# A change to a kernel

A Trainium2 kernel in Tile. Each change is traced through the code before it is run; then its result is given, and at the end why.

## The inputs

From the reference program:

~~~python
D_MODEL = 1024
BATCH = 1
SEQ = 256
DEPTH = 1
MIX_WIDTH = D_MODEL
MOBA_HEAD_DIM = 64
MOBA_WIDTH = MIX_WIDTH // 2
MOBA_HEADS = MOBA_WIDTH // MOBA_HEAD_DIM
MOBA_BLOCK = 256
MOBA_TOPK = 3
MOBA_Q_CHUNK = 64
GDN_HEAD_DIM = 128
GDN_WIDTH = MIX_WIDTH - MOBA_WIDTH
GDN_HEADS = GDN_WIDTH // GDN_HEAD_DIM
GDN_CONV = 4
GDN_CHUNK = 64
N_GROUPS = 4
EXPERTS_PER_GROUP = 8
EXPERT_TOPK = 2
EXPERT_FF = D_MODEL // 4
RMS_EPS = 1e-6
IN_SPLITS = (MOBA_WIDTH, MOBA_WIDTH, MOBA_WIDTH, 3 * GDN_WIDTH, GDN_WIDTH, GDN_HEADS, GDN_HEADS)
IN_PROJ_WIDTH = 3 * MOBA_WIDTH + 4 * GDN_WIDTH + 2 * GDN_HEADS
GRID_W = 64
CTX_LEN = 256
HEAD_DIM = 64
A_HEADS = 8
A_KV_HEADS = 2
A_WINDOW = 128
A_BLOCK = 128
B_HEADS = 8
NA_MAX_KH = 8
NA_KW = 16
NA_ROW_BLOCK = 2
A_WIDTH = A_HEADS * HEAD_DIM
A_KV_WIDTH = A_KV_HEADS * HEAD_DIM
B_WIDTH = B_HEADS * HEAD_DIM
MIX_WIDTH_2 = A_WIDTH + B_WIDTH
IN_COLS = A_WIDTH + 2 * A_KV_WIDTH + 3 * B_WIDTH
N_MOD = 6
ROPE_BASE = 10000.0
EPS = 1e-6
def setup_inputs(seed=0):
    out = dict(first_inputs(seed))
    for name, value in second_inputs(seed + 1).items():
        if name != "x":
            out[name + "_2"] = value
    return out
def setup_inputs(seed=0):
    import zlib
    import numpy as np
    out = dict(_drawn_inputs(seed))
    spreads = {}
    factors = {'gdn_norm': 3.549,
     'final_norm': 2.919,
     'b_mod_2': 3.455,
     'norm1_g_2': 6.725,
     'qn_a_2': 8.0,
     'kn_a_2': 8.0,
     'sink_a_2': 8.0,
     'qn_b_2': 8.0,
     'kn_b_2': 8.0,
     'rpb_b_2': 25.646,
     'on_a_2': 13.955,
     'on_b_2': 19.901,
     'norm2_g_2': 3.933}
    for name, (base, spread) in spreads.items():
        noise = np.random.default_rng([zlib.crc32(name.encode()), seed]).standard_normal(out[name].shape)
        drawn = base * np.exp(spread * noise) if base else spread * noise
        out[name] = __import__('jax').numpy.asarray(drawn.astype(out[name].dtype))
    for name, factor in factors.items():
        out[name] = (out[name] * factor).astype(out[name].dtype)
    return out
~~~

## The kernel

This version passes the check below. Parts that the changes do not touch are left out, as marked.

~~~python
from contextlib import ExitStack
import numpy as np
import concourse.bass as bass
import concourse.tile as tile
from concourse import mybir
from concourse._compat import with_exitstack
F32 = mybir.dt.float32
F32R = mybir.dt.float32r
BF16 = mybir.dt.bfloat16
AF = mybir.ActivationFunctionType
ALU = mybir.AluOpType
AX = mybir.AxisListType
PSUM = bass.MemoryType.PSUM
P = 128
D = 1024
EPS = 1e-6
NEG = -1.0e30
C_ID, C_TRI = 0, 128
C_IO = 256
C_DN = C_IO + 32
C_SP = C_DN + 8
C_BM = C_SP + 1
C_SL = C_BM + 4
C_ROPE = C_SL + 2
C_CM = C_ROPE + 256
C_J = C_CM + 64
C_W = C_J + P
def constants():
# ... lines 29 to 40 left out
    for tt in range(2):
        t = tt * P + i
        for half, pos in ((0, t // 64), (1, t % 64)):
# ... lines 44 to 53 left out
    for n in range(7):
        b = 1 << n
        same = (i[:, None] // (2 * b)) == (i[None, :] // (2 * b))
        m = same & ((i[:, None] // b) % 2 == 1) & ((i[None, :] // b) % 2 == 0)
        l[:, n] = m if n else m.T
    e = i[:32, None, None] == 4 * np.arange(8)[None, :, None] + (i // 32)[None, None, :]
    return {"cst": c, "lvl": l.reshape(P, -1), "cst2": e.reshape(32, -1).astype(np.float32)}
@with_exitstack
def tile_kernel(ctx: ExitStack, tc: tile.TileContext, I, out, dbg=None):
    nc = tc.nc
    PE, ACT, DVE, POOL, SP = nc.tensor, nc.scalar, nc.vector, nc.gpsimd, nc.sync
    const = ctx.enter_context(tc.tile_pool(name="const", bufs=1))
    ring = ctx.enter_context(tc.tile_pool(name="ring", bufs=NRING))
    pers = ctx.enter_context(tc.tile_pool(name="pers", bufs=1))
    pso = ctx.enter_context(tc.tile_pool(name="pso", bufs=1, space=PSUM))
    S_ = {}
    def open_stage(name, psum):
        st = ExitStack()
        S_["act"] = st.enter_context(tc.tile_pool(name="act_" + name, bufs=1, reuse_waits="tile"))
        if psum:
            S_["ps"] = st.enter_context(tc.tile_pool(name="ps_" + name, bufs=1, space=PSUM, reuse_waits="tile"))
        S_["banks"] = psum
        S_["tmp"] = S_["act"]
        S_["junk"] = {"a": ("g2", G2), "c": ("jk", 2), "d": ("prb2", 3)}[name]
        return st
    def at(shape, tag, name, bufs=1, dt=F32):
        return S_["act"].tile(shape, dt, tag=tag, name=name, bufs=bufs)
    def open_part(name, psum):
        st = ExitStack()
        S_["tmp"] = st.enter_context(tc.tile_pool(name="tmp_" + name, bufs=1, reuse_waits="tile"))
        S_["ps"] = st.enter_context(tc.tile_pool(name="ps_" + name, bufs=1, space=PSUM, reuse_waits="tile"))
        S_["banks"] = psum
        return st
    def tmp_(shape, tag, name, bufs=1, dt=F32):
        return S_["tmp"].tile(shape, dt, tag=tag, name=name, bufs=bufs)
    def pt_(shape, tag, name):
        return S_["ps"].tile(shape, F32, tag=tag, name=name, bufs=S_["banks"][tag])
    def psm(shape, name, tag="sm"):
        return pso.tile(shape, F32, tag=tag, name=name)
    def dump(name, ap):
        if dbg and name in dbg:
            SP.dma_start(dbg[name], ap)
    nblk = [0]
    def load_block(src, name, extra=0):
        nblk[0] += 1
        if extra and nblk[0] % (NRING + extra) < extra:
            t = at([P, 2048], "rx", name, bufs=extra)
        else:
            t = ring.tile([P, 2048], F32, tag="blk", name=name)
        v = t.rearrange("p (a b) -> p a b", a=src.shape[1])
        SP.dma_start(v, src)
        return v
    def cols(w, c0, n=256):
        return w[:, c0:c0 + n].rearrange("(p k) c -> p k c", k=8)
    def rows(w, r0):
        return w[r0:r0 + 256].rearrange("(k p) c -> p k c", p=P)
    def split_w(v, name):
        hi = at(list(v.shape), "whi", name + "h", bufs=2, dt=F32R)
        lo = at(list(v.shape), "wlo", name + "l", bufs=2, dt=F32R)
        ACT.activation(hi, v, AF.Copy)
        DVE.tensor_tensor(lo, v, hi, op=ALU.subtract)
        return hi, lo
    def mm3(ps, lh, ll, rh, rl, start, stop):
        PE.matmul(ps, lhsT=lh, rhs=rh, start=start, stop=False)
        PE.matmul(ps, lhsT=lh, rhs=rl, start=False, stop=False)
        PE.matmul(ps, lhsT=ll, rhs=rh, start=False, stop=stop)
    def bc(ap, n):
        return ap[..., None].to_broadcast(list(ap.shape) + [n])
    def bcast_dma(dst, src, n):
        POOL.dma_start(dst, bass.AP(tensor=src.tensor, offset=src.offset, ap=[[0, P], [1, n]]))
    def rstd_of(ssq, n, mean, eps, name):
        v = tmp_([P, n], "rv", name + "v", bufs=4)
        DVE.tensor_scalar(v, ssq, mean, eps, op0=ALU.mult, op1=ALU.add)
        r = tmp_([P, n], "rs", name, bufs=4)
        S_["pow"] = POOL.tensor_tensor(r, v, mhalf[:, :n], op=ALU.pow)
        return r
    def row_rstd(src, name):
        ssq = tmp_([P, 2], "ssq", name + "q", bufs=2)
        tag, n_ = S_["junk"]
        j0 = tmp_([P, D], tag, "jk0", bufs=n_, dt=BF16)
        j1 = tmp_([P, D], tag, "jk1", bufs=n_, dt=BF16)
        ACT.activation(j0, src[:, 0], AF.Square, accum_out=ssq[:, 0:1])
        DVE.scalar_tensor_tensor(j1, src[:, 1], 1.0, src[:, 1], op0=ALU.mult, op1=ALU.mult, accum_out=ssq[:, 1:2])
        return rstd_of(ssq, 2, 1.0 / D, EPS, name)
    def diags(r, name):
        dg = tmp_([P, 2, P], "dg", name, bufs=2)
        for tt in range(2):
            DVE.tensor_scalar(dg[:, tt], ident, r[:, tt:tt + 1], None, op0=ALU.mult)
        return dg
    def scaled_T(src, dg, tag):
        for kp in range(4):
            pt = pt_([P, 2, 256], tag, "pt")
            for kk in range(2):
                for tt in range(2):
                    PE.matmul(pt[:, kk, tt * P:(tt + 1) * P], lhsT=src[:, tt, 2 * kp + kk::8], rhs=dg[:, tt] if dg is not None else ident,
                              start=True, stop=True)
            for kk in range(2):
                yield 2 * kp + kk, pt[:, kk]
    stage = open_stage("a", {"pj": 2, "rec": 3, "tr": 1})
    cst = const.tile([P, C_W], F32)
    ident = cst[:, C_ID:C_ID + P]
    tri = cst[:, C_TRI:C_TRI + P]
    cols_ = const.tile([P, 4, 8], F32)
    gA, gF, gN1, gN2 = (cols_[:, i] for i in range(4))
    lvl = at([P, 7, P], "lvl", "lvl", dt=BF16)
    x = pers.tile([P, 2, D], F32, tag="x", name="x")
    xv = I["x"][0].rearrange("(a p) d -> p a d", p=P)
    for tt in range(2):
        SP.dma_start(x[:, tt], xv[:, tt])
    SP.dma_start(cst, I["cst"])
    SP.dma_start(gA, I["attn_norm"][0].rearrange("(p k) -> p k", k=8))
    ones1 = const.tile([P, 1], F32)
    DVE.memset(ones1, 1.0)
    mhalf = const.tile([P, 16], F32)
    DVE.memset(mhalf, -0.5)
    identb = const.tile([P, P], BF16)
    maskn = const.tile([P, P], BF16)
    maskc = const.tile([P, P], BF16)
    DVE.tensor_copy(identb, ident)
    DVE.tensor_scalar(maskn, tri, -NEG, NEG, op0=ALU.mult, op1=ALU.add)
    r0 = row_rstd(x, "r0")
    early = S_["pow"].ins
    dg = diags(r0, "dg0")
    hth = at([P, 8, 256], "hth", "hth", dt=F32R)
    htl = at([P, 8, 256], "htl", "htl", dt=F32R)
    for k, p in scaled_T(x, dg, "rec"):
        ACT.activation(hth[:, k], p, AF.Copy, scale=gA[:, k:k + 1])
        DVE.scalar_tensor_tensor(htl[:, k], p, gA[:, k:k + 1], hth[:, k], op0=ALU.mult, op1=ALU.subtract)
    w_in = I["w_in"][0]
    with tc.issue_after(early):
        cw48 = at([48, P], "cw48", "cw48")
        POOL.dma_start(cw48, I["conv_w"][0].rearrange("i (c p) -> (i c) p", p=P))
        wgab = at([P, 8, 8], "wgab", "wgab")
        POOL.dma_start(wgab, cols(w_in, 3584, 8))
        agd = const.tile([P, 8], F32)
        bcast_dma(agd[:, 0:4], I["A_log"], 4)
# ... lines 190 to 193 left out
        c2t = pers.tile([P, 2, 8], F32, tag="c2t", name="c2t")
        POOL.dma_start(c2t[:, 0], I["c_2"][0].rearrange("(p k) -> p k", k=8))
        POOL.dma_start(c2t[:, 1], I["c_ctx_2"].rearrange("(p k) -> p k", k=8))
        bmc = pers.tile([P, 6, 8], F32, tag="bmc", name="bmc")
        POOL.dma_start(bmc, I["b_mod_2"][0].rearrange("(s p k) -> p s k", s=6, k=8))
        for i, nm in enumerate(("ffn_norm", "norm1_g_2", "norm2_g_2")):
            POOL.dma_start(cols_[:, 1 + i], I[nm][0].rearrange("(p k) -> p k", k=8))
    pc = pt_([P, 48], "tr", "pc")
    PE.transpose(pc, cw48, cst[:48, C_ID:C_ID + 48])
    cw = const.tile([P, 4, 12], F32)
    DVE.tensor_copy(cw.rearrange("p a b -> p (a b)"), pc)
    sc2t = pers.tile([P, 2, 8], F32, tag="sc2t", name="sc2t")
    ACT.activation(sc2t, c2t, AF.Exp, scale=-1.0)
    DVE.tensor_scalar(sc2t, sc2t, 1.0, None, op0=ALU.add)
    DVE.reciprocal(sc2t, sc2t)
    DVE.tensor_tensor(sc2t, sc2t, c2t, op=ALU.mult)
    sil = pers.tile([P, 8, 2, 16], F32, tag="sil", name="sil")
# ... lines 211 to 214 left out
    mod = pers.tile([P, 6, 8, 2], F32, tag="mod", name="mod")
    w_mod = I["w_mod_2"][0]
    def mod_steps():
        for n in range(6):
            part = at([P, D], "part", "part")
            for half in range(2):
                p = psm([P, 512], "pmod", "mo")
                wm = w_mod[:, n * D + half * 512:n * D + half * 512 + 512].rearrange("(p k) c -> p k c", k=8)
                for kk in range(2):
                    w = load_block(wm[:, 4 * kk:4 * kk + 4], "wmod")
                    for j in range(4):
                        PE.matmul(p[32 * j:32 * j + 32], lhsT=sil[:, 4 * kk + j].rearrange("p a b -> p (a b)"), rhs=w[:, j],
                                  start=kk == 0, stop=kk == 1)
                    if kk == 0:
                        yield
                ACT.activation(part[:, half * 512:half * 512 + 512], p, AF.Copy)
                if half == 0:
                    yield
            p = psm([P, 8, 2], "pcol", "mo")
            for k in range(8):
                PE.matmul(p[:, k], lhsT=part[:, k::8], rhs=cst[:, C_SL:C_SL + 2], start=True, stop=True)
            DVE.tensor_tensor(mod[:, n], p, bc(bmc[:, n], 2), op=ALU.add)
            if n in (1, 4):
                DVE.scalar_tensor_tensor(mod[:, n], mod[:, n], 1.0, bc((gN1, gN2)[n // 4], 2), op0=ALU.add, op1=ALU.mult)
            yield
    MODA = [0, 0, 1, 1, 2, 2, 2, 2, 2, 2, 2, 2, 2, 2]
    mods = mod_steps()
    def more_mod(n=1):
        for _ in range(n):
            next(mods, None)
    gT = {}
    def proj_T(c0, name):
        hi, lo = split_w(load_block(cols(w_in, c0), name), name)
        for c in range(2):
            pp_ = pt_([P, 256], "pj", name + "p")
            cs = slice(c * P, (c + 1) * P)
            for k in range(8):
                mm3(pp_, hi[:, k, cs], lo[:, k, cs], hth[:, k], htl[:, k], k == 0, k == 7)
            yield c, pp_
        more_mod(MODA.pop(0))
    pss = psm([P, 2, 8], "pss")
    def gdn_proj(kind, base):
        for half in range(2):
            for c, pp_ in proj_T(1536 + (base + 2 * half) * P, f"w{kind}{half}"):
# ... lines 259 to 266 left out
                if c == 0:
                    gpair = at([P, 2, 256], "gv" if kind == "v" else "g2", f"g{kind}{half}", bufs=2 if kind == "v" else G2)
                o = gpair[:, c]
                DVE.scalar_tensor_tensor(o, th, 1.0, a, op0=ALU.add, op1=ALU.mult)
# ... lines 271 to 283 left out
    DVE.tensor_tensor(wgl, wgab, wgh, op=ALU.subtract)
# ... lines 285 to 290 left out
    for tt in range(2):
        PE.transpose(pg[:, tt], g8[:, tt * P:(tt + 1) * P], cst[:8, C_ID:C_ID + 8])
    expA = const.tile([P, 4], F32)
# ... lines 294 to 300 left out
    DVE.tensor_scalar(s, z, 2.0, None, op0=ALU.add)
    DVE.reciprocal(s, s)
    DVE.tensor_tensor(s, s, z, op=ALU.mult)
    DVE.tensor_tensor(s2, s, s, op=ALU.mult)
# ... lines 305 to 307 left out
    DVE.scalar_tensor_tensor(pp, pp, 1.0, s, op0=ALU.add, op1=ALU.mult)
    DVE.tensor_scalar(y, y, 0.0, None, op0=ALU.max)
    DVE.scalar_tensor_tensor(gg, pp, 2.0, y, op0=ALU.mult, op1=ALU.add)
    DVE.scalar_tensor_tensor(gg, gg, -1.0, expA[:, None, :].to_broadcast([P, 2, 4]), op0=ALU.mult, op1=ALU.mult)
    DVE.tensor_scalar(bt, bt, 1.0, None, op0=ALU.add)
# ... lines 313 to 336 left out
    BT, QT = {}, {}
    for h in range(4):
        pr = pt_([P, 256], "rec", "pr")
        for tt in range(2):
# ... lines 341 to 353 left out
    TW = {}
    for blk in range(2):
        bi = 2 * blk
        W = at([P, 4, P], "g2", f"W{blk}", bufs=G2)
        T = at([P, 4, P], "g2", f"T{blk}", bufs=G2)
# ... lines 359 to 366 left out
    for n in range(1, 7):
        for blk in range(2):
            T, W = TW[blk]
# ... lines 370 to 372 left out
            U = at([P, 4, P], "g2", "U", bufs=G2)
# ... lines 374 to 384 left out
    for tt in range(2):
# ... lines 386 to 390 left out
    py = pt_([P, 4, P], "rec", "py")
# ... lines 392 to 397 left out
    DVE.tensor_tensor(vt[1], vt[1], pb, op=ALU.subtract)
    py = pt_([P, 4, P], "rec", "py")
# ... lines 400 to 404 left out
    for tt in range(2):
# ... lines 406 to 419 left out
    DVE.tensor_tensor(c2, cc, cc, op=ALU.mult)
    DVE.tensor_tensor(c2, c2, oss, op=ALU.mult)
    ro = rstd_of(c2.rearrange("p a b -> p (a b)"), 8, 1.0 / P, EPS, "ro").rearrange("p (a b) -> p a b", a=2)
    DVE.scalar_tensor_tensor(cc, cc, 0.5, ro, op0=ALU.mult, op1=ALU.mult)
    def proj_tok(c0, name):
        hi, lo = split_w(load_block(cols(w_in, c0), name), name)
        p = pt_([P, 2, 256], "pj", name + "p")
        for tt in range(2):
            ts = slice(tt * P, (tt + 1) * P)
            for k in range(8):
                mm3(p[:, tt], hth[:, k, ts], htl[:, k, ts], hi[:, k], lo[:, k], k == 0, k == 7)
        more_mod(MODA.pop(0))
        return p
    zg = at([P, 2, 512], "e4", "zg", bufs=3)
    for half in range(2):
# ... lines 435 to 444 left out
        for half in range(2):
# ... lines 446 to 448 left out
    for half in range(2):
# ... lines 450 to 453 left out
    for tt in range(2):
# ... lines 455 to 457 left out
    for hp in range(2):
        pt = pt_([P, 2, 2, P], "tr", "pto")
        for hh in range(2):
            for tt in range(2):
# ... lines 462 to 465 left out
        DVE.tensor_tensor(mixl[:, ks], pv, mixh[:, ks], op=ALU.subtract)
    pm = pt_([P, P], "tr", "pm")
    PE.transpose(pm, tri, ident)
    DVE.tensor_scalar(maskc, pm, -NEG, NEG, op0=ALU.mult, op1=ALU.add)
    mst = at([P, 4, 3, 2, 2], "mst", "mst")
    for m in range(4):
        prs = []
        st = mst[:, m]
        for s_ in range(2):
            rs = slice(64 * s_, 64 * s_ + 64)
            sc = pt_([P, 3, P], "rec", "sc")
            PE.matmul(sc[:, 0], lhsT=mqT[rs, m, 0:P], rhs=mkT[rs, m, 0:P], start=True, stop=False)
            PE.matmul(sc[:, 0], lhsT=identb, rhs=maskc, start=False, stop=True)
            s12 = sc[:, 1:3].rearrange("p a b -> p (a b)")
            PE.matmul(s12, lhsT=mqT[rs, m, P:256], rhs=mkT[rs, m], start=True, stop=False)
            PE.matmul(sc[:, 2], lhsT=identb, rhs=maskc, start=False, stop=True)
            pr_ = at([P, 3, P], "g2", "prb", bufs=G2)
            for qt, (a, b) in enumerate(((0, 1), (1, 3))):
# ... lines 484 to 490 left out
        for s_ in range(2):
            rs = slice(64 * s_, 64 * s_ + 64)
            dgm = at([P, 2, P], "dg", "dgm", bufs=2)
            for qt in range(2):
                DVE.tensor_scalar(dgm[:, qt], ident, st[:, 2, s_, qt:qt + 1], None, op0=ALU.mult)
            pt = pt_([P, 3, P], ("tr", "rec")[s_], "ptp")
            for j in range(3):
                PE.matmul(pt[:, j], lhsT=prs[s_][:, j], rhs=dgm[:, min(j, 1)], start=True, stop=True)
            pT = at([P, 3, P], "g2", "pTs", bufs=G2)
            (DVE.tensor_copy if s_ else ACT.copy)(pT, pt)
            vs = slice((2 * m + s_) * 64, (2 * m + s_) * 64 + 64)
            PE.matmul(pe_[rs], lhsT=mv[:, 0, vs], rhs=pT[:, 0:2].rearrange("p a b -> p (a b)"), start=True, stop=False)
            PE.matmul(pe_[rs, P:256], lhsT=mv[:, 1, vs], rhs=pT[:, 2], start=False, stop=True)
        ACT.activation(mixh[:, m], pe_, AF.Copy)
        DVE.tensor_tensor(mixl[:, m], pe_, mixh[:, m], op=ALU.subtract)
    po2 = [pt_([P, 512], ("pj", "pj", "rec", "rec")[i], f"po{i}") for i in range(4)]
    for n_, kb in enumerate((2, 3, 0, 1)):
        hi, lo = split_w(load_block(rows(I["w_out"][0], kb * 256), f"wo{kb}"), f"wo{kb}")
        for kk in range(2):
            k = 2 * kb + kk
            for tt in range(2):
                for nh in range(2):
                    ns = slice(nh * 512, nh * 512 + 512)
                    ts = slice(tt * P, (tt + 1) * P)
                    mm3(po2[2 * tt + nh], mixh[:, k, ts], mixl[:, k, ts], hi[:, kk, ns], lo[:, kk, ns],
                        n_ == 0 and kk == 0, n_ == 3 and kk == 1)
    for tt in range(2):
        for nh in range(2):
# ... lines 519 to 524 left out
    stage = open_stage("c", None)
    part = open_part("c1", {"gu": 2, "y": 2, "tr": 1})
    wr = tmp_([P, 8, 36], "wr", "wr")
    ACT.dma_start(wr[:, :, 0:4], I["w_group"][0].rearrange("(p k) c -> p k c", k=8))
# ... lines 529 to 532 left out
    DVE.tensor_tensor(trisb, tri, ident, op=ALU.subtract)
# ... lines 534 to 536 left out
    pl = psm([P, 2, 36], "pl")
    for k, p in scaled_T(x, None, "gu"):
        if k % 2:
            DVE.tensor_scalar(hT[:, k], p, gF[:, k:k + 1], None, op0=ALU.mult)
        else:
            ACT.activation(hT[:, k], p, AF.Copy, scale=gF[:, k:k + 1])
    r1 = row_rstd(x, "r1")
    pl36 = psm([36, 256], "pl36")
    for k in range(8):
        PE.matmul(pl36, lhsT=wr[:, k], rhs=hT[:, k], start=k == 0, stop=k == 7)
# ... lines 547 to 549 left out
    for tt in range(2):
        PE.transpose(pl[:, tt], l36[:, tt * P:(tt + 1) * P], cst[:36, C_ID:C_ID + 36])
    ctr = [0]
    def sm(shape, name, dt=F32):
        ctr[0] += 1
        return tmp_(shape, f"{name}{ctr[0]}", name, dt=dt)
    L = sm([P, 2, 36], "L")
    for tt in range(2):
# ... lines 558 to 561 left out
    def first_max(v, n, dn, name):
        m = sm([P, 2], name + "m")
        DVE.tensor_reduce(m, v, axis=AX.X, op=ALU.max)
        e = sm([P, 2, n], name + "e")
        DVE.tensor_tensor(e, v, bc(m, n), op=ALU.is_equal)
        DVE.tensor_tensor(e, e, dn, op=ALU.mult)
        f = sm([P, 2], name + "f")
        DVE.tensor_reduce(f, e, axis=AX.X, op=ALU.max)
        o = sm([P, 2, n], name + "o")
        DVE.tensor_tensor(o, dn, bc(f, n), op=ALU.is_equal)
        return m, o
    gm, ohg = first_max(gl, 4, dn4, "g")
    ge = sm([P, 2, 4], "ge")
    DVE.tensor_tensor(ge, gl, bc(gm, 4), op=ALU.subtract)
    ACT.activation(ge, ge, AF.Exp)
    ig4 = sm([P, 2, 4, 8], "ig4")
    DVE.tensor_tensor(ig4, el, bc(ohg, 8), op=ALU.mult)
# ... lines 579 to 582 left out
    DVE.scalar_tensor_tensor(ig2, oh1, NEG, ig, op0=ALU.mult, op1=ALU.add)
    m2_, oh2 = first_max(ig2, 8, dn8, "t2")
    sel8 = sm([P, 2, 8], "sel8")
    DVE.tensor_tensor(sel8, oh1, oh2, op=ALU.add)
    sel = sm([P, 2, 4, 8], "sel")
    selb = sm([P, 2, 32], "selb", BF16)
    for tt in range(2):
        DVE.tensor_tensor(sel[:, tt], bc(ohg[:, tt], 8), sel8[:, tt][:, None, :].to_broadcast([P, 4, 8]), op=ALU.mult)
    sel = sel.rearrange("p a g e -> p a (g e)")
    DVE.tensor_copy(selb, sel)
    prk = psm([P, 2, 32], "prk")
    PE.matmul(prk[:, 0], lhsT=trisb, rhs=selb[:, 0], start=True, stop=True)
    PE.matmul(prk[:, 1], lhsT=onesb, rhs=selb[:, 0], start=True, stop=False)
    PE.matmul(prk[:, 1], lhsT=trisb, rhs=selb[:, 1], start=False, stop=True)
    rrp = at([P, 2, 32], "rrp", "rrp")
    DVE.scalar_tensor_tensor(rrp, prk, 1.0, sel, op0=ALU.add, op1=ALU.mult)
    pgr = sm([P, 2], "pgr")
    DVE.tensor_reduce(pgr, ge, axis=AX.X, op=ALU.add)
    e2 = sm([P, 2], "e2")
    DVE.tensor_tensor(e2, m2_, m1_, op=ALU.subtract)
    ACT.activation(e2, e2, AF.Exp)
    den = sm([P, 2], "den")
    DVE.scalar_tensor_tensor(den, e2, 1.0, pgr, op0=ALU.add, op1=ALU.mult)
    DVE.reciprocal(den, den)
    wth = sm([P, 2, 8], "wth")
    DVE.tensor_tensor(wth, oh2, bc(e2, 8), op=ALU.mult)
    DVE.tensor_tensor(wth, wth, oh1, op=ALU.add)
    DVE.tensor_tensor(wth, wth, bc(den, 8), op=ALU.mult)
    comb = at([P, 2, 4, 8], "comb", "comb")
    for tt in range(2):
        DVE.tensor_tensor(comb[:, tt], bc(ohg[:, tt], 8), wth[:, tt][:, None, :].to_broadcast([P, 4, 8]), op=ALU.mult)
    comb = comb.rearrange("p a g e -> p a (g e)")
    ovm = sm([P, 2, 32], "ovm")
    DVE.tensor_scalar(ovm, rrp, 32.5, None, op0=ALU.is_gt)
    ovc = sm([P, 2, 32], "ovc")
    DVE.tensor_tensor(ovc, ovm, comb, op=ALU.mult)
    ovn = sm([P, 1], "ovn")
    DVE.tensor_reduce(ovn, ovm, axis=AX.XY, op=ALU.add)
    pov = psm([1, 1], "pov")
    PE.matmul(pov, lhsT=ovn, rhs=ones1, start=True, stop=True)
    ovi = sm([1, 1], "ovi", mybir.dt.int32)
    DVE.tensor_copy(ovi, pov)
    def wexp(w, e, k, name):
        return load_block(w[e // 8, e % 8].rearrange("(p k) c -> p k c", k=k), name, RX)
    wg_, wu_, wd_ = I["w_gate"][0], I["w_up"][0], I["w_down"][0]
    hs = tmp_([P, 2, D], "e8", "hs")
    hhi = at([P, 2, D], "hhi", "hhi", dt=F32R)
    hlo = at([P, 2, D], "hlo", "hlo", dt=F32R)
    S = at([P, 2, 32, 32], "S", "S", dt=F32R)
    io = cst[:, C_IO:C_IO + 32]
    for g in range(4):
        for tt in range(2):
            DVE.tensor_tensor(S[:, tt, 8 * g:8 * g + 8], io[:, None, :].to_broadcast([P, 8, 32]),
                              bc(rrp[:, tt, 8 * g:8 * g + 8], 32), op=ALU.is_equal)
    with tc.high_priority(offset=HP):
        for tt in range(2):
            DVE.tensor_scalar(hs[:, tt], x[:, tt], r1[:, tt:tt + 1], None, op0=ALU.mult)
            ACT.activation(hhi[:, tt], hs[:, tt], AF.Copy)
            DVE.tensor_tensor(hlo[:, tt], hs[:, tt], hhi[:, tt], op=ALU.subtract)
    S = S.rearrange("p a e s -> p a (e s)")
    kvw = {}
    first = [wexp(wg_, j, 8, "eg") for j in range(4)] + [wexp(wu_, j, 8, "eu") for j in range(4)] + [wexp(wd_, j, 2, "ed") for j in range(4)]
    nov = nc.values_load(ovi, min_val=0, max_val=512)
    with tc.If(nov > 0):
        with tc.For_i(0, 32, 1) as e:
            def wov(w, k):
                src = w.rearrange("g e (p k) c -> (g e) p k c", k=k)[bass.ds(e, 1)].rearrange("e p k c -> (e p) k c")
                v = tmp_([P, 2048], "ov", "ov", bufs=3).rearrange("p (a b) -> p a b", a=k)
                SP.dma_start(v, src)
                return v
            oc = tmp_([P, 2, 1], "oc", "oc")
            DVE.tensor_tensor(oc, ovc[:, :, bass.ds(e, 1)], r1[:, :, None], op=ALU.mult)
            wv = [wov(wg_, 8), wov(wu_, 8)]
            hids = []
            for tt in range(2):
                ts = slice(tt * P, (tt + 1) * P)
                pgu = pt_([P, 2, 256], "gu", "pgu")
                for half in range(2):
                    for k in range(8):
                        PE.matmul(pgu[:, half], lhsT=hT[:, k, ts], rhs=wv[half][:, k], start=k == 0, stop=k == 7)
                sg = tmp_([P, 256], "sg", "sg", bufs=2)
                ACT.activation(sg, pgu[:, 0], AF.Silu, scale=r1[:, tt:tt + 1])
                DVE.scalar_tensor_tensor(sg, sg, oc[:, tt], pgu[:, 1], op0=ALU.mult, op1=ALU.mult)
                pt = pt_([P, 2, P], "tr", "pth")
                for k2 in range(2):
                    PE.transpose(pt[:, k2], sg[:, k2::2], ident)
                hid = tmp_([P, 2, P], "hid", "hid", bufs=2)
                ACT.activation(hid, pt, AF.Copy)
                hids.append(hid)
            wd = wov(wd_, 2)
            for tt in range(2):
                for nh in range(2):
# ... lines 675 to 679 left out
    part.close()
    part = open_part("c2", {"gu": 2, "y": 2, "tr": 1, "cx": 1})
    def gather(g):
        xg = tmp_([P, 8, 256], "xg", f"xg{g}", bufs=2)
        for kp in range(4):
            p = pt_([P, 2, 256], "y", "pgat")
            for kk in range(2):
                k = 2 * kp + kk
                n = 0
                for tt in range(2):
                    for hx in (hhi, hlo):
                        PE.matmul(p[:, kk], lhsT=hx[:, tt, k::8], rhs=S[:, tt, g * 256:g * 256 + 256],
                                  start=n == 0, stop=n == 3)
                        n += 1
            for kk in range(2):
                k = 2 * kp + kk
                if kk:
                    DVE.tensor_scalar(xg[:, k], p[:, kk], gF[:, k:k + 1], None, op0=ALU.mult)
                else:
                    ACT.activation(xg[:, k], p[:, kk], AF.Copy, scale=gF[:, k:k + 1])
        return xg
    xg = gather(0)
    combh = at([P, 2, 32], "combh", "combh", dt=F32R)
    combl = at([P, 2, 32], "combl", "combl", dt=F32R)
    DVE.tensor_copy(combh, comb)
    DVE.tensor_tensor(combl, comb, combh, op=ALU.subtract)
    pcw = psm([P, 8, 4], "pcw")
    for u in range(8):
        n = 0
        for tt in range(2):
            for cx in (combh, combl):
                PE.matmul(pcw[:, u], lhsT=S[:, tt, u * P:(u + 1) * P], rhs=cx[:, tt, 4 * u:4 * u + 4],
                          start=n == 0, stop=n == 3)
                n += 1
# ... lines 714 to 716 left out
    DVE.tensor_reduce(cwt, cwm, axis=AX.X, op=ALU.add)
    prt = psm([32, 256], "prt")
    for tt in range(2):
# ... lines 720 to 722 left out
    ST = at([P, 8, 256], "ST", "ST", dt=F32R)
    for u in range(8):
        p = psm([P, 256], "pst")
        PE.matmul(p, lhsT=esel[:, u * P:(u + 1) * P], rhs=rrT, start=True, stop=True)
        DVE.tensor_scalar(ST[:, u], p, cst[:, C_SP:C_SP + 1], None, op0=ALU.is_equal)
    gq64 = pers.tile([P, 4, 64], F32, tag="gq64", name="gq64")
    for i, nm in enumerate(("qn_a_2", "kn_a_2", "qn_b_2", "kn_b_2")):
        bcast_dma(gq64[:, i], I[nm], 64)
    gcol = pers.tile([P, 4], F32, tag="gcol", name="gcol")
# ... lines 732 to 737 left out
    def head_norm(p, nh, dst, name):
        src = p.rearrange("p t (n d) -> p t n d", d=64)
        sq = tmp_([P, 2, nh, 64], "hsq", "hsq", bufs=2)
        ACT.activation(sq, src, AF.Square)
        ss = tmp_([P, 2, nh], "hss", "hss", bufs=4)
        DVE.tensor_reduce(ss, sq, axis=AX.X, op=ALU.add)
        r = rstd_of(ss.rearrange("p a b -> p (a b)"), 2 * nh, 1.0 / 64, EPS, name).rearrange("p (a b) -> p a b", a=2)
        DVE.tensor_tensor(dst, src, bc(r, 64), op=ALU.mult)
    rope = cst[:, C_ROPE:C_ROPE + 256].rearrange("p (t s c) -> p t s c", t=2, s=2)
    def do_rope(src, nh, i, dst):
        t2 = tmp_([P, 2, nh, 64], "hsq", "rt2", bufs=2)
        cosg, sing = rgt[:, i, :, 0], rgt[:, i, :, 1]
        for h in range(2):
            for b in range(2):
                o, i_ = 32 * h + 16 * b, 32 * h + 16 * (1 - b)
                DVE.tensor_tensor(t2[:, :, :, o:o + 16], src[:, :, :, i_:i_ + 16],
                                  sing[:, :, None, o:o + 16].to_broadcast([P, 2, nh, 16]), op=ALU.mult)
        DVE.tensor_tensor(dst, src, cosg[:, :, None, :].to_broadcast([P, 2, nh, 64]), op=ALU.mult)
        DVE.tensor_tensor(dst, dst, t2, op=ALU.add)
    def kv_a(p, s, tag):
        DVE.tensor_copy(va[s], p[:, :, P:256])
        kn_ = tmp_([P, 2, 2, 64], "qn_", "kn_", bufs=2)
        head_norm(p[:, :, 0:P], 2, kn_, "rka")
        if s == 0:
            kr = tmp_([P, 2, 2, 64], "qn_", "kr", bufs=2)
            do_rope(kn_, 2, 1, kr)
            kn_ = kr
        kd = tmp_([P, 2, 2, 2, 64], "kd", "kd")
        for tt in range(2):
            DVE.tensor_copy(kd[:, tt], kn_[:, tt][:, :, None, :].to_broadcast([P, 2, 2, 64]))
        pt = pt_([P, 2, 256], tag, "pka")
        for kvh in range(2):
            for tt in range(2):
                PE.transpose(pt[:, kvh, tt * P:(tt + 1) * P], kd[:, tt, kvh].rearrange("p a b -> p (a b)"), ident)
        if s == 0:
            ACT.activation(kTa[s], pt, AF.Copy)
        else:
            ACT.activation(kTa[s], pt, AF.Copy, scale=gcol[:, 1:2])
    def qk_heads(p, half, dst, gi, tag, rope_=False):
        n_ = tmp_([P, 2, 4, 64], "qn_", "qn_", bufs=2)
        head_norm(p, 4, n_, "rq")
        if rope_:
            n2 = tmp_([P, 2, 4, 64], "qn_", "qr_", bufs=2)
            do_rope(n_, 4, 0, n2)
            n_ = n2
        pt = pt_([P, 2, 256], tag, "pqk")
        for tt in range(2):
            for m in range(2):
                PE.transpose(pt[:, m, tt * P:(tt + 1) * P], n_[:, tt, 2 * m:2 * m + 2].rearrange("p a b -> p (a b)"), ident)
        if rope_:
            ACT.activation(dst[:, 2 * half:2 * half + 2], pt, AF.Copy)
        else:
            ACT.activation(dst[:, 2 * half:2 * half + 2], pt, AF.Copy, scale=gcol[:, gi:gi + 1])
    kTa, kTb, va, vb = [None] * 2, [None] * 2, [None] * 2, [None] * 2
    def kv_tiles(s, make):
        kTa[s] = make([P, 2, 256], f"kTa{s}")
        kTb[s] = make([P, 4, 256], f"kTb{s}")
        va[s] = make([P, 2, P], f"va{s}")
        vb[s] = make([P, 2, 512], f"vb{s}")
    kvc = ctx.enter_context(tc.tile_pool(name="kvc", bufs=1, side="right", reuse_waits="tile"))
    kv_tiles(1, lambda shape, nm: kvc.tile(shape, F32, tag=nm, name=nm))
    w_in2 = I["w_in_2"][0]
    for u in range(8):
        if u % 2 == 0 and u:
            xg = gather(u // 2)
        gw = first[:4] if u == 0 else [wexp(wg_, 4 * u + j, 8, "eg") for j in range(4)]
        uw = first[4:8] if u == 0 else [wexp(wu_, 4 * u + j, 8, "eu") for j in range(4)]
        dw = first[8:] if u == 0 else [wexp(wd_, 4 * u + j, 2, "ed") for j in range(4)]
        if u == 7:
            for c0 in (512, 1280, 1536, 1792, 2048):
                kvw[c0] = load_block(cols(w_in2, c0), f"kv{c0}")
        pgu = pt_([P, 2, 256], "gu", "pgu")
        o = (u % 2) * P
        for half, ww in ((0, gw), (1, uw)):
            for k in range(8):
                for j in range(4):
                    PE.matmul(pgu[32 * j:32 * j + 32, half], lhsT=xg[:, k, o + 32 * j:o + 32 * j + 32], rhs=ww[j][:, k],
                              start=k == 0, stop=k == 7)
        sg = tmp_([P, 256], "sg", "sg", bufs=2)
        ACT.activation(sg, pgu[:, 0], AF.Silu)
        DVE.scalar_tensor_tensor(sg, sg, cwt[:, u:u + 1], pgu[:, 1], op0=ALU.mult, op1=ALU.mult)
        pt = pt_([P, 2, P], "tr", "pth")
        for k2 in range(2):
            PE.transpose(pt[:, k2], sg[:, k2::2], ident)
        hid = tmp_([P, 2, P], "hid", "hid", bufs=2)
        ACT.activation(hid, pt, AF.Copy)
        yh = tmp_([P, 2, 512], "yh", "yh", dt=F32R)
        yl = tmp_([P, 2, 512], "yl", "yl", dt=F32R)
        for nh in range(2):
            py = pt_([P, 512], "y", "pyd")
            for k2 in range(2):
                for j in range(4):
                    PE.matmul(py[32 * j:32 * j + 32], lhsT=hid[:, k2, 32 * j:32 * j + 32],
                              rhs=dw[j][:, k2, nh * 512:nh * 512 + 512], start=k2 == 0, stop=k2 == 1)
            ACT.activation(yh[:, nh], py, AF.Copy)
            DVE.tensor_tensor(yl[:, nh], py, yh[:, nh], op=ALU.subtract)
            for tt in range(2):
                p = psm([P, 512], "psc", ("sm", "mo")[tt])
                PE.matmul(p, lhsT=ST[:, u, tt * P:(tt + 1) * P], rhs=yh[:, nh], start=True, stop=False)
                PE.matmul(p, lhsT=ST[:, u, tt * P:(tt + 1) * P], rhs=yl[:, nh], start=False, stop=True)
                ns = slice(nh * 512, nh * 512 + 512)
                DVE.tensor_tensor(x[:, tt, ns], x[:, tt, ns], p, op=ALU.add)
        if u == 6:
            cx = tmp_([P, 2, D], "xg", "cx", bufs=2)
            for tt in range(2):
                SP.dma_start(cx[:, tt], I["ctx_2"][0][tt * P:(tt + 1) * P])
            dg = diags(row_rstd(cx, "rc"), "dgc")
            hcT = at([P, 8, 256], "hhi", "hcT")
            for k, p in scaled_T(cx, dg, "cx"):
                DVE.tensor_scalar(hcT[:, k], p, mod[:, 1, k, 1:2], mod[:, 0, k, 1:2], op0=ALU.mult, op1=ALU.add)
    def proj_ctx(c0, name):
        p = pt_([P, 2, 256], "cx", name + "p")
        for tt in range(2):
            for k in range(8):
                PE.matmul(p[:, tt], lhsT=hcT[:, k, tt * P:(tt + 1) * P], rhs=kvw[c0][:, k], start=k == 0, stop=k == 7)
        return p
    kv_a(proj_ctx(512, "cka"), 1, "tr")
    for half in range(2):
        qk_heads(proj_ctx(1280 + 256 * half, "ckb"), half, kTb[1], 3, "tr")
    for half in range(2):
        DVE.tensor_copy(vb[1][:, :, half * 256:half * 256 + 256], proj_ctx(1792 + 256 * half, "cvb"))
    part.close()
    stage.close()
    stage = open_stage("d", {"big": 4, "tr": 2})
    fB = at([P, D], "g1B", "fB")
    bcast_dma(fB, I["final_norm"], D)
    r2 = row_rstd(x, "r2")
    for tt in range(2):
        DVE.scalar_tensor_tensor(x[:, tt], x[:, tt], r2[:, tt:tt + 1], fB, op0=ALU.mult, op1=ALU.mult)
    dump("X", x)
    rgt = at([P, 2, 2, 2, 64], "rg", "rg")
    for i in range(2):
        for tt in range(2):
            DVE.tensor_tensor(rgt[:, i, tt, 0], rope[:, tt, 0], gq64[:, i], op=ALU.mult)
            rs_ = rope[:, tt, 1].rearrange("p (h b c) -> p h b c", h=2, b=2)
            ro_ = rgt[:, i, tt, 1].rearrange("p (h b c) -> p h b c", h=2, b=2)
            gsw = gq64[:, i].rearrange("p (h b c) -> p h b c", h=2, b=2)
            for b in range(2):
                DVE.tensor_tensor(ro_[:, :, b], rs_[:, :, b], gsw[:, :, 1 - b], op=ALU.mult)
    sinkB = at([P, 8], "sinkB", "sinkB")
    bcast_dma(sinkB, I["sink_a_2"], 8)
    nsink = at([P, 8], "nsink", "nsink")
    DVE.tensor_scalar(nsink, sinkB, -1.0, None, op0=ALU.mult)
    on8 = at([8, P], "on8", "on8")
    ACT.dma_start(on8[0:4], I["on_a_2"][0].rearrange("(m p) -> m p", p=P))
    ACT.dma_start(on8[4:8], I["on_b_2"][0].rearrange("(m p) -> m p", p=P))
    pon = psm([P, 8], "pon")
    PE.transpose(pon, on8, cst[:8, C_ID:C_ID + 8])
    onT = at([P, 8], "onT", "onT")
    DVE.tensor_copy(onT, pon)
    bias = at([P, 8, 6, 64], "bias", "bias")
    rpb = I["rpb_b_2"]
    for half, row0 in ((0, 5), (1, 4)):
        for h in range(8):
            SP.dma_start(bias[64 * half:64 * half + 64, h],
                           bass.AP(tensor=rpb.tensor, offset=rpb.offset + h * 465 + row0 * 31 - 48,
                                   ap=[[1, 64], [31, 6], [1, 64]]))
    def mod_T(src, name, g, sh):
        dg = diags(row_rstd(src, name), "dg" + name)
        hi = at([P, 8, 256], "hth", "hi" + name, dt=F32R)
        lo = at([P, 8, 256], "htl", "lo" + name, dt=F32R)
        for k, p in scaled_T(src, dg, "tr"):
            t = at([P, 256], "mt", "mt", bufs=3)
            DVE.tensor_scalar(t, p, g[:, k, 0:1], sh[:, k, 0:1], op0=ALU.mult, op1=ALU.add)
            ACT.activation(hi[:, k], t, AF.Copy)
            DVE.tensor_tensor(lo[:, k], t, hi[:, k], op=ALU.subtract)
        return hi, lo
    hth, htl = mod_T(x, "rl", mod[:, 1], mod[:, 0])
    def row_bc(col, tag, name):
        t = at([P, D], tag, name)
        v = t.rearrange("p (q k) -> p k q", k=8)
        for kb in range(2):
            p = pt_([P, 4, P], "big", "prb")
            for k in range(4):
                PE.matmul(p[:, k], lhsT=col[:, 4 * kb + k:4 * kb + k + 1].to_broadcast([P, P]), rhs=ident, start=True, stop=True)
            ACT.activation(v[:, 4 * kb:4 * kb + 4], p, AF.Copy)
        return t
    kv_tiles(0, lambda shape, nm: at(shape, nm, nm))
    qTa = at([P, 4, 256], "qTa", "qTa")
    qTb = at([P, 4, 256], "qTb", "qTb")
    def proj_lat(c0, name):
        hi, lo = split_w(kvw[c0] if c0 in kvw else load_block(cols(w_in2, c0), name), name)
        p = pt_([P, 2, 256], "big", name + "p")
        for tt in range(2):
            ts = slice(tt * P, (tt + 1) * P)
            for k in range(8):
                mm3(p[:, tt], hth[:, k, ts], htl[:, k, ts], hi[:, k], lo[:, k], k == 0, k == 7)
        return p
    kv_a(proj_lat(512, "lka"), 0, "tr")
    for half in range(2):
        qk_heads(proj_lat(1280 + 256 * half, "lkb"), half, kTb[0], 3, "tr")
    for half in range(2):
        DVE.tensor_copy(vb[0][:, :, half * 256:half * 256 + 256], proj_lat(1792 + 256 * half, "lvb"))
    for half in range(2):
        qk_heads(proj_lat(256 * half, "lqa"), half, qTa, 0, "tr", True)
    for half in range(2):
        qk_heads(proj_lat(768 + 256 * half, "lqb"), half, qTb, 2, "tr")
    g1B = row_bc(mod[:, 2, :, 0], "g1B", "g1B")
    cm = cst[:, C_CM:C_CM + 64]
    bf = bias.rearrange("p h r c -> p (h r) c")
# ... lines 938 to 941 left out
    for typ in range(2):
        qT_ = (qTa, qTb)[typ]
        for m in range(4):
            po_ = psm([P, 256], "po", "mo")
            for qt in range(2):
# ... lines 947 to 949 left out
                for s in (1, 0):
                    for s_ in range(2):
                        rs = slice(64 * s_, 64 * s_ + 64)
                        kk_ = kTa[s][rs, m // 2] if typ == 0 else kTb[s][rs, m]
                        PE.matmul(scs[s_][:, s], lhsT=qT_[rs, m, ts], rhs=kk_, start=True, stop=s == 1)
                prs = []
                for s_ in range(2):
                    h = 2 * m + s_
                    sc = scs[s_]
                    if typ == 0:
                        PE.matmul(sc[:, 0, (1 - qt) * P:(2 - qt) * P], lhsT=identb, rhs=(maskc, maskn)[qt], start=False, stop=True)
                    else:
                        PE.matmul(sc[:, 0], lhsT=cst[:, C_J:C_J + P],
                                  rhs=bias[:, h, 2 - 2 * qt:6 - 2 * qt].rearrange("p r c -> p (r c)"), start=False, stop=True)
                    DVE.tensor_reduce(t_[:, 0, s_:s_ + 1], sc, axis=AX.XY, op=ALU.max)
                if typ == 0:
                    DVE.scalar_tensor_tensor(t_[:, 0], t_[:, 0], -0.125, nsink[:, 2 * m:2 * m + 2], op0=ALU.mult, op1=ALU.min)
                    DVE.tensor_tensor(t_[:, 3], sinkB[:, 2 * m:2 * m + 2], t_[:, 0], op=ALU.add)
                    ACT.activation(t_[:, 3], t_[:, 3], AF.Exp)
                else:
                    DVE.tensor_scalar(t_[:, 0], t_[:, 0], -0.125, None, op0=ALU.mult)
                for s_ in range(2):
# ... lines 972 to 978 left out
                for s_ in range(2):
                    dgp = at([P, P], "dgp", "dgp", bufs=4)
                    POOL.tensor_scalar(dgp, ident, t_[:, 2, s_:s_ + 1], None, op0=ALU.mult)
                    pt = pt_([P, 4, P], "tr", "ptp")
                    pf = prs[s_].rearrange("p s (a b) -> p (s a) b", b=P)
                    for j in range(4):
                        PE.matmul(pt[:, j], lhsT=pf[:, j], rhs=dgp, start=True, stop=True)
                    pT = at([P, 4, P], "pT2", "pT2", bufs=4)
                    (DVE.tensor_copy if s_ else ACT.copy)(pT, pt)
                    pTs.append(pT)
                for j in range(4):
                    for s_ in range(2):
                        h = 2 * m + s_
                        if typ == 0:
                            v_ = va[j // 2][:, j % 2, (m // 2) * 64:(m // 2) * 64 + 64]
                        else:
                            v_ = vb[j // 2][:, j % 2, h * 64:h * 64 + 64]
                        PE.matmul(po_[64 * s_:64 * s_ + 64, ts], lhsT=v_, rhs=pTs[s_][:, j], start=j == 0, stop=j == 3)
            k = 4 * typ + m
# ... lines 998 to 1010 left out
    for typ in range(2):
        pq_ = [pt_([P, 512], "big", f"pq{i}") for i in range(4)]
        for kb in range(2 * typ, 2 * typ + 2):
            hi, lo = split_w(load_block(rows(w_out2, kb * 256), f"wq{kb}"), f"wq{kb}")
            for kk in range(2):
                k = 2 * kb + kk
# ... lines 1017 to 1021 left out
        for tt in range(2):
            for nh in range(2):
                ns = slice(nh * 512, nh * 512 + 512)
                rr = rab[:, 2 * typ + tt:2 * typ + tt + 1]
                if typ == 0:
                    ACT.activation(tmp[:, tt, ns], pq_[2 * tt + nh], AF.Copy, scale=rr)
                else:
                    DVE.scalar_tensor_tensor(tmp[:, tt, ns], pq_[2 * tt + nh], rr, tmp[:, tt, ns], op0=ALU.mult, op1=ALU.add)
                    DVE.tensor_tensor(tmp[:, tt, ns], tmp[:, tt, ns], g1B[:, ns], op=ALU.mult)
                    DVE.tensor_tensor(x[:, tt, ns], x[:, tt, ns], tmp[:, tt, ns], op=ALU.add)
    g2B = row_bc(mod[:, 5, :, 0], "qTa", "g2B")
    hth, htl = mod_T(x, "rf", mod[:, 4], mod[:, 3])
    pf_ = [pt_([P, 512], "big", f"pf{i}") for i in range(4)]
    def ffn_up(b):
        ps_ = []
        for nm, w in (("fg", I["w_gate_2"][0]), ("fu", I["w_up_2"][0])):
            hi, lo = split_w(load_block(cols(w, 256 * b), nm), nm)
            p = pt_([P, 2, 256], "tr", "p" + nm)
            for c in range(2):
# ... lines 1041 to 1046 left out
        DVE.tensor_tensor(sg, sg, ps_[1], op=ALU.mult)
# ... lines 1048 to 1050 left out
        DVE.tensor_tensor(fl, sg, fh, op=ALU.subtract)
        return fh, fl
    def ffn_down(b, fh, fl):
        dh, dl = split_w(load_block(rows(I["w_down_2"][0], 256 * b), "fd"), "fd")
        for c in range(2):
            for tt in range(2):
                for nh in range(2):
                    ns = slice(nh * 512, nh * 512 + 512)
                    ts = slice(tt * P, (tt + 1) * P)
                    mm3(pf_[2 * tt + nh], fh[:, c, ts], fl[:, c, ts], dh[:, c, ns], dl[:, c, ns],
                        b == 0 and c == 0, b == 10 and c == 1)
# ... lines 1062 to 1066 left out
    for tt in range(2):
# ... lines 1068 to 1073 left out
NRING = 8
RX = 4
G2 = 15
HP = 0
_INS = ['x', 'attn_norm', 'w_in', 'conv_w', 'A_log', 'dt_bias', 'gdn_norm', 'w_out', 'ffn_norm',
# ... lines 1079 to 1081 left out
_OUTS = [((1, 256, 1024), 'float32')]
def kernel(**inputs):
# ... lines 1084 to 1092 left out
    for name, value in given.items():
        a = _np.ascontiguousarray(value)
        arrays[f"in_{name}_dram"] = a
        args[name] = nc.dram_tensor(f"in_{name}_dram", a.shape, _mybir.dt.from_np(a.dtype), kind="ExternalInput").ap()
    shape, dtype = _OUTS[0]
    out = nc.dram_tensor("out_0_dram", shape, _mybir.dt.from_np(_np.dtype(dtype)), kind="ExternalOutput").ap()
# ... lines 1099 to 1103 left out
~~~

## The check

Each version is built for the chip and then run in the instruction-level simulator with its race detector on. The run must end, and the outputs must be finite and agree with the reference within bounds. A version can fail by a data race, a semaphore race, a deadlock, NaN or inf, wrong values, a read of memory that it has not written, or a refusal by the build. The simulator fills memory that was never written with NaN and refuses most reads of bytes that still belong to an earlier tile. Tile gives a tile its slot at its first write; tiles of one tag take their slots in the order in which the code first writes them, while other ready work may be reordered; a deadlock over slots is found when the kernel is built.

## Change 1, to the kernel above

~~~diff
--- before.py
+++ after.py
@@ -93,11 +93,9 @@
     def dump(name, ap):
         if dbg and name in dbg:
             SP.dma_start(dbg[name], ap)
-    nblk = [0]
-    def load_block(src, name, extra=0):
-        nblk[0] += 1
-        if extra and nblk[0] % (NRING + extra) < extra:
-            t = at([P, 2048], "rx", name, bufs=extra)
+    def load_block(src, name, extra=False):
+        if extra:
+            t = at([P, 2048], "rx", name, bufs=RX)
         else:
             t = ring.tile([P, 2048], F32, tag="blk", name=name)
         v = t.rearrange("p (a b) -> p a b", a=src.shape[1])
@@ -622,9 +620,11 @@
     PE.matmul(pov, lhsT=ovn, rhs=ones1, start=True, stop=True)
     ovi = sm([1, 1], "ovi", mybir.dt.int32)
     DVE.tensor_copy(ovi, pov)
+    wg_, wu_, wd_ = I["w_gate"][0], I["w_up"][0], I["w_down"][0]
+    nexp = [0]
     def wexp(w, e, k, name):
-        return load_block(w[e // 8, e % 8].rearrange("(p k) c -> p k c", k=k), name, RX)
-    wg_, wu_, wd_ = I["w_gate"][0], I["w_up"][0], I["w_down"][0]
+        nexp[0] += 1
+        return load_block(w[e // 8, e % 8].rearrange("(p k) c -> p k c", k=k), name, nexp[0] % (3 if e < 20 else 2) == 0)
     hs = tmp_([P, 2, D], "e8", "hs")
     hhi = at([P, 2, D], "hhi", "hhi", dt=F32R)
     hlo = at([P, 2, D], "hlo", "hlo", dt=F32R)
@@ -797,15 +797,44 @@
     kvc = ctx.enter_context(tc.tile_pool(name="kvc", bufs=1, side="right", reuse_waits="tile"))
     kv_tiles(1, lambda shape, nm: kvc.tile(shape, F32, tag=nm, name=nm))
     w_in2 = I["w_in_2"][0]
+    def ctx_norm():
+        cx = load_block(I["ctx_2"][0].rearrange("(a p) d -> p a d", p=P), "cx")
+        dg = diags(row_rstd(cx, "rc"), "dgc")
+        t = at([P, 8, 256], "hhi", "hcT")
+        for k, p in scaled_T(cx, dg, "cx"):
+            DVE.tensor_scalar(t[:, k], p, mod[:, 1, k, 1:2], mod[:, 0, k, 1:2], op0=ALU.mult, op1=ALU.add)
+        return t
+    def proj_ctx(c0, name):
+        p = pt_([P, 2, 256], "cx", name + "p")
+        for tt in range(2):
+            for k in range(8):
+                PE.matmul(p[:, tt], lhsT=hcT[:, k, tt * P:(tt + 1) * P], rhs=kvw[c0][:, k], start=k == 0, stop=k == 7)
+        return p
+    def ctx_heads():
+        kv_a(proj_ctx(512, "cka"), 1, "tr")
+        yield
+        for half in range(2):
+            qk_heads(proj_ctx(1280 + 256 * half, "ckb"), half, kTb[1], 3, "tr")
+            yield
+        for half in range(2):
+            DVE.tensor_copy(vb[1][:, :, half * 256:half * 256 + 256], proj_ctx(1792 + 256 * half, "cvb"))
+            yield
+    ctxh = ctx_heads()
     for u in range(8):
-        if u % 2 == 0 and u:
-            xg = gather(u // 2)
+        if u == 2:
+            xg = gather(1)
+        if u == 4:
+            xg, xg3 = gather(2), gather(3)
+            hcT = ctx_norm()
+        if u == 6:
+            xg = xg3
+        if u >= 5:
+            for c0 in ((512, 1280), (1536, 1792), (2048,))[u - 5]:
+                kvw[c0] = load_block(cols(w_in2, c0), f"kv{c0}")
+                next(ctxh)
         gw = first[:4] if u == 0 else [wexp(wg_, 4 * u + j, 8, "eg") for j in range(4)]
         uw = first[4:8] if u == 0 else [wexp(wu_, 4 * u + j, 8, "eu") for j in range(4)]
         dw = first[8:] if u == 0 else [wexp(wd_, 4 * u + j, 2, "ed") for j in range(4)]
-        if u == 7:
-            for c0 in (512, 1280, 1536, 1792, 2048):
-                kvw[c0] = load_block(cols(w_in2, c0), f"kv{c0}")
         pgu = pt_([P, 2, 256], "gu", "pgu")
         o = (u % 2) * P
         for half, ww in ((0, gw), (1, uw)):
@@ -837,25 +866,6 @@
                 PE.matmul(p, lhsT=ST[:, u, tt * P:(tt + 1) * P], rhs=yl[:, nh], start=False, stop=True)
                 ns = slice(nh * 512, nh * 512 + 512)
                 DVE.tensor_tensor(x[:, tt, ns], x[:, tt, ns], p, op=ALU.add)
-        if u == 6:
-            cx = tmp_([P, 2, D], "xg", "cx", bufs=2)
-            for tt in range(2):
-                SP.dma_start(cx[:, tt], I["ctx_2"][0][tt * P:(tt + 1) * P])
-            dg = diags(row_rstd(cx, "rc"), "dgc")
-            hcT = at([P, 8, 256], "hhi", "hcT")
-            for k, p in scaled_T(cx, dg, "cx"):
-                DVE.tensor_scalar(hcT[:, k], p, mod[:, 1, k, 1:2], mod[:, 0, k, 1:2], op0=ALU.mult, op1=ALU.add)
-    def proj_ctx(c0, name):
-        p = pt_([P, 2, 256], "cx", name + "p")
-        for tt in range(2):
-            for k in range(8):
-                PE.matmul(p[:, tt], lhsT=hcT[:, k, tt * P:(tt + 1) * P], rhs=kvw[c0][:, k], start=k == 0, stop=k == 7)
-        return p
-    kv_a(proj_ctx(512, "cka"), 1, "tr")
-    for half in range(2):
-        qk_heads(proj_ctx(1280 + 256 * half, "ckb"), half, kTb[1], 3, "tr")
-    for half in range(2):
-        DVE.tensor_copy(vb[1][:, :, half * 256:half * 256 + 256], proj_ctx(1792 + 256 * half, "cvb"))
     part.close()
     stage.close()
     stage = open_stage("d", {"big": 4, "tr": 2})
~~~

### Trace

1. The diff, hunk by hunk.
- Hunk 1: `load_block` loses `nblk`; `extra` becomes a flag that picks tag "rx" (`RX` = 4 slots, stage pool) or tag "blk" (`NRING` = 8 slots, pool `ring`).
- Hunk 2: `wexp` counts its own calls in `nexp` and uses "rx" on every third call for e < 20, every second call for e ≥ 20.
- Hunk 3: `ctx_norm` loads `cx` into a "blk" slot and writes `hcT` under tag "hhi" at u = 4. `gather(2)` and `gather(3)` both run at u = 4 (tag "xg", 2 slots). The five `kvw` blocks load at u = 5, 6, 7 into "blk", each followed by one step of `ctx_heads` (PSUM tags "cx", "tr").
- Hunk 4: the old context code at u = 6 and after the loop is removed.

2. Slots that an ordinary iteration needs. The gate matmuls run `for k in range(8): for j in range(4)`, so the four `gw` blocks are live together and are released when half 0 ends. The `uw` blocks follow, then the `dw` blocks, read under `rhs=dw[j][:, k2, ...]` for both `nh`. A group of four is therefore the smallest set that has to hold slots at once; twelve need not be live together.

3. `first` is loaded before the `tc.If` block, and its readers come after it. Calls 1 to 12 have e < 4, so "rx" is taken at 3, 6, 9, 12: four "rx" and eight "blk". That fills 4 + 8 slots exactly. The body of the If loads through tag "ov" and needs neither tag. Earlier "blk" tiles of stage a have their readers in stage a. The set fits.

4. The split by iteration. Iteration u makes calls 12u+1 to 12u+12.
- u = 1: calls 13 to 24, "rx" at 15, 18, 21, 24; groups take 3, 3, 2 "blk" slots.
- u = 4: e = 16 to 19, still modulus 3; calls 49 to 60, same pattern.
- u = 5: e = 20, calls 61 to 72, "rx" on even calls; each group is 2 "blk" + 2 "rx".
- u = 7: calls 85 to 96, the same; six "blk", six "rx".
Six "rx" tiles per iteration share four slots: gate 2, up 2, and the down pair waits for the gate matmuls, which need neither. No cycle arises on "rx".

5. How long the `kvw` blocks live. Stage d reads them again: `split_w(kvw[c0] if c0 in kvw else load_block(...), name)`. So each holds its "blk" slot until stage d. Free "blk" slots are 8 − 2 = 6 at u = 5, 8 − 4 = 4 at u = 6, 8 − 5 = 3 at u = 7. Does a group still fit at u = 7? "blk" order there is kv2048, then calls 85, 87 (gate), 89, 91 (up), 93, 95 (down). Calls 85, 87 and 89 take the three slots. The gate matmuls need 85, 87 and "rx" 86, 88, all of which get slots once u = 6 ends. They release two slots for 91 and 93; the up matmuls then release 89 and 91 for 95. Two per group against three free slots runs through, provided any free slot may be taken.

6. That proviso needs testing: if slots were handed out in strict rotation, a held `kvw` slot would block the eighth later "blk" tile. After kv512 come kv1280, six blocks of u = 5, then kv1536 as the eighth, which would wait for stage d. The passing code cannot decide this: its five `kvw` loads precede eight "blk" tiles of u = 7 in the code, and the fourth of those is the eighth after kv512, whose release also lies in stage d. That code built, which corrects the previous sentence: strict rotation would have deadlocked it, so slots come from the free pool. It also ran u = 7 with three free slots and groups of up to four "blk" or fewer.

7. The SP queue order. A load waiting for a slot holds later loads of its tag. At u = 5 the order is kv512, kv1280, gate, up, down. kv512 waits only for releases by `cx` or u = 4 blocks, whose readers need nothing issued later. At u = 4, `cx` precedes calls 49 to 60 and waits on u = 3 blocks. Both of these waits point to earlier readers.

8. Tag "hhi", one slot. `t = at([P, 8, 256], "hhi", "hcT")` needs the release of `hhi`, whose last readers are the matmuls of `gather(3)`. These now stand just before `ctx_norm`, since `xg, xg3 = gather(2), gather(3)` comes first. `gather(3)` needs an "xg" slot: xg0 is released after u = 1, xg1 after u = 3, xg2 takes one and xg3 the other after the u = 3 gate/up matmuls. Those precede it in the code. Both tiles hold 2048 four-byte elements per partition. No cycle.

9. Values of `xg`. u = 2, 3 read xg1; u = 4, 5 read xg2; `if u == 6: xg = xg3` serves 6, 7. This equals the old `gather(u // 2)`. `gather` reads `hhi`, `hlo`, `S`, `gF`, none changed by the loop; the loop's updates go to `x`.

10. `cx` and names. The source `(a p) d -> p a d` has shape [128, 2, 1024]; `load_block` views 2048 columns as a = 2, b = 1024, rows tt·128 + p as before. `proj_ctx` looks up `hcT` in the enclosing function when the generator runs, first at u = 5, after `hcT = ctx_norm()` at u = 4. Five `next(ctxh)` calls meet five yields, in the order 512, 1280, 1536, 1792, 2048, each directly after its `kvw[c0]` is set. `rgt` is untouched, as s = 1 and `rope_` is False. `gcol` is declared before the loop; its writers lie in lines left out. `mod` is written by `mod_steps`, whose draining is partly left out; reading it two iterations earlier passes no printed writer inside the loop.

11. PSUM and small tags. "cx" has one bank: the four `scaled_T` tiles are each read by DVE before the next, then each `proj_ctx` tile is read by `head_norm` or `tensor_copy`. In `proj_ctx` the tt = 0 group ends before `start` of tt = 1; the Trainium skill, "PSUM — Partial Sum Buffer", states that a first matmul clears bits and leaves data. "tr" has one bank: `pka`/`pqk` now alternate with `pth`, each read by ACT before the next is written, and `pka` depends on nothing in the later iteration. "qn_", "hsq", "hss", "rv", "rs" are used in the same order as before. Bank count stays 2 + 2 + 1 + 1 plus the two of `pso`.

12. Space. No tag is added: "rx", "blk", "xg", "hhi" keep their sizes, and `cx` leaves "xg" for an existing slot. The removed block carried only Tile's tracked dependencies, which move with the code.

13. Forecast. No read precedes its writer, the arithmetic is unchanged and space does not grow. The riskiest new access is the "blk" demand at u = 7 with five slots held by `kvw`; it is closed by `nexp[0] % (3 if e < 20 else 2) == 0`, which limits each group to two "blk" tiles against three free. A slot deadlock at build is the remaining possibility, but the version is expected to pass.

Verdict before the run: it passes the check (chance of passing: 80 in 100).

### Result

The version passed the check.

## Why change 1 passed

A near version deadlocked:

~~~text
DeadlockException: Deadlock detected!
Tile eu_3921 (needed by I-3922, InstDMACopy from kernel.py::104) is waiting for a slot of tag 'blk' of pool 'ring' (bufs=8); all of that tag's slots are held by eu_3915, eu_3917, eu_3919, kv1280_3523, kv1536_3695, kv1792_3730, kv2048_3887, kv512_3484.
If the tiles on a line above must be live at the same time, raise bufs= for their tag or give some of them another tag.
  line 1109, in kernel: with _tile.TileContext(nc, schedule_with_timeline_sim=True) as tc:
~~~

From that version to this one:

~~~diff
--- before.py
+++ after.py
@@ -94,9 +94,7 @@
         if dbg and name in dbg:
             SP.dma_start(dbg[name], ap)
-    nblk = [0]
-    def load_block(src, name, extra=0):
-        nblk[0] += 1
-        if extra and nblk[0] % (NRING + extra) < extra:
-            t = at([P, 2048], "rx", name, bufs=extra)
+    def load_block(src, name, extra=False):
+        if extra:
+            t = at([P, 2048], "rx", name, bufs=RX)
         else:
             t = ring.tile([P, 2048], F32, tag="blk", name=name)
@@ -623,7 +621,9 @@
     ovi = sm([1, 1], "ovi", mybir.dt.int32)
     DVE.tensor_copy(ovi, pov)
+    wg_, wu_, wd_ = I["w_gate"][0], I["w_up"][0], I["w_down"][0]
+    nexp = [0]
     def wexp(w, e, k, name):
-        return load_block(w[e // 8, e % 8].rearrange("(p k) c -> p k c", k=k), name, RX)
-    wg_, wu_, wd_ = I["w_gate"][0], I["w_up"][0], I["w_down"][0]
+        nexp[0] += 1
+        return load_block(w[e // 8, e % 8].rearrange("(p k) c -> p k c", k=k), name, nexp[0] % (3 if e < 20 else 2) == 0)
     hs = tmp_([P, 2, D], "e8", "hs")
     hhi = at([P, 2, D], "hhi", "hhi", dt=F32R)
~~~

The tightest place is tag "blk" at u = 7. Stage d reads the five `kvw` blocks again through `split_w(kvw[c0] if c0 in kvw else ...)`, so they keep five of the eight slots and three remain. The loop `for k in range(8): for j in range(4)` reads all four blocks of a gate or up group before any is released, so a group with four "blk" tiles cannot run. This rule comes from the code, and the message confirms it.

The line that keeps it right is `nexp[0] % (3 if e < 20 else 2) == 0`. From e = 20 every second call goes to "rx", so each group takes two "blk" and two "rx" tiles.

The near version chose by `nblk[0] % (NRING + extra) < extra`, which gives runs of four "rx" and eight "blk", with a phase set by every `load_block` call. There the up group fell wholly on "blk": kv512, kv1280, kv1536, kv1792, kv2048 and three `eu` tiles held all eight slots, and eu_3921 waited. With kv2048 loaded, this is u = 7. The original kernel has the same selector, and in twelve consecutive calls a run of four "rx" touches at most two of the three groups, so one group always falls wholly on "blk". The original escapes because its `kvw` loads under `if u == 7:` stand after `gw`, `uw` and `dw`, so they take their slots only after the expert blocks of u = 7. That deadlock gave no program; the simulator pass settles nothing about the chip.

The trace in hindsight. Step 5 decided it: five slots held by `kvw`, three free at u = 7, two "blk" tiles per group; the recount agrees. Step 6 misread the original: "its five `kvw` loads precede eight "blk" tiles of u = 7" is false, as those loads follow the twelve expert loads. "The passing code cannot decide this" was therefore true, and its retraction, "strict rotation would have deadlocked it", has no support. "It also ran u = 7 with three free slots" is false too: the original's groups of four "blk" got their slots before any `kvw` block, and four against three free slots is the near version's deadlock. Step 6 inferred free-pool allocation from the original build, which does not show it; the result settles it, as kv1536, eighth "blk" after kv512, got a slot. Step 10 rested on left-out lines for `gcol` and `mod`; the pass shows both written in time.

To carry over. When a change keeps tiles of a tag alive into a later stage, subtract them from `bufs` and compare the remainder with the largest set of that tag that one interleaved matmul loop reads together, for the loops whose tiles take their slots after the kept ones. Where a counter picks the tag, run the counter for the tightest iteration.
